# A change to a kernel

A Trainium2 kernel in raw Bass. Each change is traced through the code before it is run; then its result is given, and at the end why.

## The inputs

From the reference program:

~~~python
D_MODEL = 1024
BATCH = 1
SEQ = 256
DEPTH = 2
D_CONF = 512
CONF_KERNEL = 31
D_SHORT = 512
SHORT_KERNEL = 3
D_FF_DENSE = 2816
N_EXPERTS = 8
TOP_K = 2
D_FF_EXPERT = 3584
RMS_EPS = 1e-6
LN_EPS = 1e-5
IN_COLS = 2 * D_CONF + 3 * D_SHORT + 2 * D_MODEL
kernel_name = "hybrid_conformer_shortconv_moe_trunk"
_drawn_inputs = setup_inputs
def setup_inputs(seed: int = 0) -> dict:
    key = jax.random.key(seed)
    keys = iter(jax.random.split(key, 64))
    nrm = lambda shape, scale: jax.random.normal(next(keys), shape, jnp.float32) * scale
    gain = lambda n: 1.0 + nrm((n,), 0.02)
    inp = {"x": nrm((BATCH, SEQ, D_MODEL), 1.0)}
    for l in range(DEPTH):
        p = f"l{l}_"
        inp[p + "norm1"] = gain(D_MODEL)
        inp[p + "w_in"] = nrm((D_MODEL, IN_COLS), D_MODEL ** -0.5)
        inp[p + "conv_a"] = nrm((CONF_KERNEL, D_CONF), CONF_KERNEL ** -0.5)
        inp[p + "conv_a_bias"] = nrm((D_CONF,), 0.02)
        inp[p + "ln_a_g"] = gain(D_CONF)
        inp[p + "ln_a_b"] = nrm((D_CONF,), 0.02)
        inp[p + "w_a"] = nrm((D_CONF, D_MODEL), D_CONF ** -0.5)
        inp[p + "conv_b"] = nrm((SHORT_KERNEL, D_SHORT), SHORT_KERNEL ** -0.5)
        inp[p + "w_b"] = nrm((D_SHORT, D_MODEL), D_SHORT ** -0.5)
        inp[p + "w_o"] = nrm((D_MODEL, D_MODEL), D_MODEL ** -0.5)
        inp[p + "norm2"] = gain(D_MODEL)
        if l % 2 == 0:
            inp[p + "ffn_w1"] = nrm((D_MODEL, D_FF_DENSE), D_MODEL ** -0.5)
            inp[p + "ffn_w3"] = nrm((D_MODEL, D_FF_DENSE), D_MODEL ** -0.5)
            inp[p + "ffn_w2"] = nrm((D_FF_DENSE, D_MODEL), D_FF_DENSE ** -0.5)
        else:
            inp[p + "router"] = nrm((D_MODEL, N_EXPERTS), D_MODEL ** -0.5)
            inp[p + "moe_w1"] = nrm((N_EXPERTS, D_MODEL, D_FF_EXPERT), D_MODEL ** -0.5)
            inp[p + "moe_w3"] = nrm((N_EXPERTS, D_MODEL, D_FF_EXPERT), D_MODEL ** -0.5)
            inp[p + "moe_w2"] = nrm((N_EXPERTS, D_FF_EXPERT, D_MODEL), D_FF_EXPERT ** -0.5)
    inp["final_norm"] = gain(D_MODEL)
    return inp
def setup_inputs(seed=0):
    import zlib
    import numpy as np
    out = dict(_drawn_inputs(seed))
    spreads = {}
    factors = {'l0_ln_a_g': 4.146,
     'l0_ln_a_b': 10.0,
     'l1_conv_a_bias': 4.214,
     'l1_ln_a_g': 13.762,
     'l1_ln_a_b': 64.0,
     'final_norm': 21.239,
     'l0_norm2': 4.213,
     'l1_norm2': 4.19,
     'l1_norm1': 2.965}
    for name, (base, spread) in spreads.items():
        noise = np.random.default_rng([zlib.crc32(name.encode()), seed]).standard_normal(out[name].shape)
        drawn = base * np.exp(spread * noise) if base else spread * noise
        out[name] = __import__('jax').numpy.asarray(drawn.astype(out[name].dtype))
    for name, factor in factors.items():
        out[name] = (out[name] * factor).astype(out[name].dtype)
    return out
~~~

## The kernel

This version passes the check below. Parts that the changes do not touch are left out, as marked.

~~~python
from contextlib import ExitStack
import concourse.bass as bass
from concourse import mybir
F32 = mybir.dt.float32
F32R = mybir.dt.float32r
I32 = mybir.dt.int32
ALU = mybir.AluOpType
ACT = mybir.ActivationFunctionType
AX = mybir.AxisListType
P = 128
BANK = 512
UNIT = 2048
# ... lines 13 to 16 left out
class Unit:
    def __init__(self, fixed, item=0, step=0):
        self.n = item * 42 + step * 6 + fixed
        self.first_round = fixed < SPLIT_SLOTS
        self.first_raw_round = fixed < RAW_SLOTS
        self.raw = fixed % RAW_SLOTS
        self.split = fixed % SPLIT_SLOTS
        self.loads = item * 7 + step + (fixed // RAW_SLOTS + 1)
def trunk(nc, ins, out):
    x_in = ins["x"]
    _, SEQ, D = x_in.shape
    TT = SEQ // P
    KD = D // P
# ... lines 30 to 32 left out
    FD = ins["l0_ffn_w1"].shape[1]
    E, _, FE = ins["l1_moe_w1"].shape
    assert TT == 2 and KD == 8 and NC == 4 and CS == C == BANK and D == 2 * BANK
    MOE_CHUNKS = FE // BANK
    assert MOE_CHUNKS == 7 and FE % BANK == 0
    DENSE_CHUNKS = FD // BANK
    assert FD == DENSE_CHUNKS * BANK + BANK // 2
# ... lines 40 to 43 left out
    U_WA = U_WB + 2
    U_WO = U_WA + 2
    MIX_UNITS = U_WO + 4
    FFN_UNITS = 6 * DENSE_CHUNKS + 3
    LAYER_UNITS = MIX_UNITS + FFN_UNITS
# ... lines 49 to 51 left out
    GDENSE = TT * (DENSE_CHUNKS + 1)
    def rows(w, k):
        return w.rearrange("(k p) n -> p k n", p=P)[:, k[0]:k[1], :]
    def layer_units(l):
        w_in = ins[f"l{l}_w_in"]
        out_ = [rows(w_in, (4 * u, 4 * u + 4))[:, :, c:c + BANK] for c in z_cols for u in range(2)]
        for name, tiles in (("w_b", NC), ("w_a", NC), ("w_o", KD)):
            out_ += [rows(ins[f"l{l}_{name}"], (j, j + 2)) for j in range(0, tiles, 2)]
        return out_
    def dense_units():
        w1, w3, w2 = (ins[f"l0_ffn_{n}"] for n in ("w1", "w3", "w2"))
        out_ = []
        for c in range(DENSE_CHUNKS):
# ... lines 65 to 68 left out
        last = BANK * DENSE_CHUNKS
        out_ += [rows(w, (0, KD))[:, :, last:FD] for w in (w1, w3)]
        out_ += [rows(w2, (4 * DENSE_CHUNKS - 4 + 2 * u, 4 * DENSE_CHUNKS - 2 + 2 * u)) for u in range(2)]
        out_ += [rows(w2, (4 * DENSE_CHUNKS, FD // P))]
# ... lines 73 to 77 left out
    with ExitStack() as ctx:
        def sb(name, shape, dt=F32):
            return ctx.enter_context(nc.sbuf_tensor(name, [P] + shape, dt))
# ... lines 81 to 91 left out
        actT_hi = sb("actT_hi", [KD, SEQ], F32R)
        actT_lo = sb("actT_lo", [KD, SEQ], F32R)
# ... lines 94 to 102 left out
        params = [sb(f"params{l}", [NPAR]) for l in range(2)]
        gain = sb("gain", [D])
        ident = sb("ident", [P])
        mean_of = sb("mean_of", [P])
        ones = sb("ones", [P])
        before = sb("before", [P])
        sumsq = sb("sumsq", [10])
        rstd = sb("rstd", [10])
# ... lines 111 to 118 stand in the diff
        logits = sb("logits", [TT, E])
        pair_gt = sb("pair_gt", [TT, E, E])
        pair_eq = sb("pair_eq", [TT, E, E])
        rank = sb("rank", [TT, E])
        chosen = sb("chosen", [TT, E])
        top = sb("top", [TT])
        prob = sb("prob", [TT, E])
        total = sb("total", [TT])
# ... lines 127 to 142 left out
        ps = ctx.enter_context(nc.psum_tensor("ps", [P, 8, BANK], F32))
# ... lines 144 to 148 left out
        x_landed = [sem(f"x_landed{t}") for t in range(2)]
# ... lines 150 to 190 left out
        x_ready = sem("x_ready")
        dve_step = sem("dve_step")
# ... lines 193 to 197 left out
        router_hi_ready = sem("router_hi_ready")
        router_ready = sem("router_ready")
        logits_done = sem("logits_done")
# ... lines 201 to 204 left out
        items_ready = sem("items_ready")
# ... lines 206 to 221 left out
        RESIDUALS = 3
        scatter_banks = ((2, 3), (5, 7))
        block = ctx.enter_context(nc.Block())
        def moe_unit(kind, i, c, u):
            if kind != "down":
                at = u + (0 if kind == "w1" else 2)
                return Unit(MOE0 + at, i) if isinstance(c, int) and c == 0 else Unit(MOE0 - 2 + at, i, c)
            if isinstance(c, int) and c == MOE_CHUNKS:
                return Unit(MOE0 + 6 * MOE_CHUNKS - 2 + u, i)
            return Unit(MOE0 + 2 + u, i, c)
        def items_of(eng):
            eng.wait_ge(items_ready, 1)
# ... lines 234 to 246 left out
        def load_gain(eng, k):
            if k:
                eng.wait_ge(h_ready, 2 * k)
            eng.dma_start(gain[:, :], norms[k].rearrange("(a d) -> a d", a=1).to_broadcast([P, D])
                          ).then_inc(gain_landed if k else first_gain_landed, 16)
        @block.sync
        def _(eng):
            def load(u, src):
                if not u.first_raw_round:
                    eng.wait_ge(unit_lo, u.n - (RAW_SLOTS - 1))
                k = src.shape[1]
# ... lines 258 to 269 stand in the diff
                        for u in range(2):
                            cols = slice(0, BANK) if isinstance(c, int) else bass.ds(c * BANK, BANK)
                            load(moe_unit(kind, i, c, u), w[e, :, 4 * u:4 * u + 4, cols])
                def down(c):
                    for u in range(2):
                        load(moe_unit("down", i, c, u), moe_down[e, :, bass.ds(4 * (c - 1) + 2 * u, 2), :])
                up(0)
                with eng.Fori(1, MOE_CHUNKS) as c:
# ... lines 278 to 292 left out
        def _(eng):
            step = [0]
            def done(ins_):
                step[0] += 1
                ins_.then_inc(pool_step, 1)
                eng.wait_ge(pool_step, step[0])
# ... lines 299 to 324 left out
            with nc.allow_non_contiguous_dma(reason="the router's rows are eight floats"):
                eng.dma_start(router[:, :, :], ins["l1_router"].rearrange("(k p) e -> p k e", p=P)
                              ).then_inc(router_landed, 16)
            for l in range(2):
                load_gain(eng, 2 * l + 1)
                if l:
                    eng.wait_ge(lnsilu_ready, NC * l)
                for n in range(ACT_TAPS):
                    c = DVE_TILES + n % (NC - DVE_TILES)
                    acc = conv_a[:, c, :]
                    if n < NC - DVE_TILES:
                        eng.wait_ge(tap_ready, ACT_TAPS * l + n + 1)
                        eng.tensor_scalar(acc, tap(n), params[l][:, BIAS + c:BIAS + c + 1], None,
                                          ALU.add).then_inc(tap_added, 1)
                    else:
                        eng.wait_ge(tap_added, ACT_TAPS * l + n + 1 - (NC - DVE_TILES))
                        eng.wait_ge(tap_ready, ACT_TAPS * l + n + 1)
                        eng.tensor_tensor(acc, acc, tap(n), ALU.add).then_inc(tap_added, 1)
                load_gain(eng, 2 * l + 2)
        @block.scalar
        def _(eng):
            def hi(u):
                eng.wait_ge(raw_landed[u.raw], u.loads * 16)
                if not u.first_round:
                    eng.wait_ge(unit_done, u.n - (SPLIT_SLOTS - 1))
                nc.scalar.activation(w_hi[u.split][:, :], raw[u.raw][:, :], ACT.Copy).then_inc(unit_hi, 1)
            def norm(k, t):
                if k == 0:
                    eng.wait_ge(x_landed[t], 16)
                elif k < 4:
                    eng.wait_ge(x_ready, 4 * (k - 1) + 2 * t + 2)
                nc.scalar.activation(h[:, t, :], x[:, t, :], ACT.Square, scale=float(D) ** -0.5,
                                     accum_out=sumsq[:, 2 * k + t:2 * k + t + 1]).then_inc(sumsq_ready, 1)
            def transposed_hi(r, t):
                eng.wait_ge(tT_done, 2 * r + t + 1)
                for b in range(2):
                    nc.scalar.activation(actT_hi[:, 4 * b:4 * b + 4, P * t:P * t + P],
                                         ps[:, 4 + 2 * t + b, :].rearrange("p (k n) -> p k n", k=4),
                                         ACT.Copy).then_inc(tT_hi, 1)
            def norm_block(k, r, m):
                norm(k, 0)
                hi(Unit(m + 1))
                transposed_hi(r, 0)
                norm(k, 1)
                transposed_hi(r, 1)
                hi(Unit(m + 2))
            def chunk_banks(k):
                return 2 * (k % 3)
            def from_z(l, k, func, dst, ready, free=None):
                eng.wait_ge(unit_done, LAYER_UNITS * l + 2 * k + 2)
                if free is not None:
                    eng.wait_ge(*free)
                for t in range(TT):
                    last = nc.scalar.activation(dst(t), ps[:, chunk_banks(k) + t, :], func)
                    if ready is not gate_ready or t == TT - 1:
                        last.then_inc(ready, 1)
            def mixer(l):
                U = LAYER_UNITS * l
                made = [0]
                def taps(count):
                    for n in range(made[0], min(made[0] + count, ACT_TAPS)):
# ... lines 386 to 391 left out
                        nc.scalar.activation(tap(n), convin_a[:, c, k:k + SEQ], ACT.Copy,
                                             scale=params[l][:, k * NC + c:k * NC + c + 1]).then_inc(tap_ready, 1)
                        made[0] = n + 1
                for j in range(3, 6):
                    hi(Unit(U + j))
                from_z(l, A_GATE, ACT.Sigmoid, lambda t: gates[:, t, BANK:2 * BANK], sig_ready,
                       (g_ready, GDENSE) if l else None)
                hi(Unit(U + 6))
                if l == 0:
                    for m in range(2):
                        eng.wait_ge(paramsT_done, m + 1)
                        nc.scalar.activation(params[m][:, :], ps[:, 6 + m, 0:NPAR], ACT.Copy).then_inc(params_ready, 1)
                hi(Unit(U + 7))
                from_z(l, S_C, ACT.Copy, lambda t: gates[:, t, 0:BANK], c_ready)
                for t in range(TT):
# ... lines 407 to 411 left out
                    nc.scalar.activation(convin_a[:, :, KA - 1 + P * t:KA - 1 + P * t + P],
                                         ps[:, 6 + t, :].rearrange("p (c n) -> p c n", c=NC),
                                         ACT.Copy).then_inc(convin_a_ready, 1)
                for j in range(8, 12):
                    hi(Unit(U + j))
                    taps(TAPS_PER_UNIT)
                from_z(l, S_B, ACT.Copy, lambda t: b_tok[:, t, :], b_ready)
                for t in range(TT):
# ... lines 420 to 422 left out
                    nc.scalar.activation(convin_b[:, :, KB - 1 + P * t:KB - 1 + P * t + P],
                                         ps[:, 6 + t, :].rearrange("p (c n) -> p c n", c=NC),
                                         ACT.Copy).then_inc(convin_b_ready, 1)
                for k in range(G0, NZ - 1):
                    for j in range(2):
                        hi(Unit(U + 2 * k + 2 + j))
# ... lines 429 to 434 left out
                nc.scalar.activation(branch_hi[1][:, :, :], conv_b[:, :, :], ACT.Copy).then_inc(branch_hi_ready[1], 1)
                hi(Unit(U + U_WB))
# ... lines 437 to 440 left out
                hi(Unit(U + U_WB + 1))
# ... lines 442 to 446 left out
                hi(Unit(U + U_WA))
# ... lines 448 to 454 left out
                nc.scalar.activation(branch_hi[0][:, :, :].rearrange("p c n -> p (c n)"), act,
                                     ACT.Copy).then_inc(branch_hi_ready[0], 1)
                hi(Unit(U + U_WA + 1))
                hi(Unit(U + U_WO))
                transposed_hi(3 * l + 1, 0)
                hi(Unit(U + U_WO + 1))
                hi(Unit(U + U_WO + 2))
                transposed_hi(3 * l + 1, 1)
                hi(Unit(U + U_WO + 3))
            def chunk_silu(done_n, g, nt, width):
                eng.wait_ge(unit_done, done_n)
                if not (isinstance(g, int) and g == 0):
                    eng.wait_ge(g_ready, g)
                for t in range(nt):
                    nc.scalar.activation(silu[:, t, 0:width], ps[:, 4 + t, 0:width], ACT.Silu).then_inc(silu_ready, 1)
            def gT_high(g, nt, width):
                for t in range(nt):
                    eng.wait_ge(gT_done, g + t + 1)
                    k = width // P
                    nc.scalar.activation(gT_hi[:, 0:k, P * t:P * t + P],
                                         ps[:, 4 + t, 0:width].rearrange("p (k n) -> p k n", k=k),
                                         ACT.Copy).then_inc(gT_hi_ready, 1)
            def dense():
                F = MIX_UNITS
                hi(Unit(F + 3))
                chunk_silu(F + 2, 0, TT, BANK)
                for c in range(1, DENSE_CHUNKS):
                    b = F + 6 * c - 2
                    for j in range(4):
                        hi(Unit(b + j))
                    chunk_silu(b + 2, TT * c, TT, BANK)
                    hi(Unit(b + 4))
                    gT_high(TT * (c - 1), TT, BANK)
                    hi(Unit(b + 5))
                b = F + 6 * DENSE_CHUNKS - 2
                hi(Unit(b))
                hi(Unit(b + 1))
                chunk_silu(b + 1, TT * DENSE_CHUNKS, TT, BANK // 2)
                hi(Unit(b + 2))
                gT_high(TT * (DENSE_CHUNKS - 1), TT, BANK)
                hi(Unit(b + 3))
# ... lines 496 to 509 stand in the diff
            hi(Unit(LAYER_UNITS))
            norm_block(2, 3, LAYER_UNITS)
            mixer(1)
            hi(Unit(MOE0))
            norm_block(3, 5, MOE0)
            eng.wait_ge(shifted_ready, 1)
            nc.scalar.activation(prob[:, :, :], logits[:, :, :], ACT.Exp).then_inc(exp_ready, 1)
            def up(i, c, skip=0):
                units = [moe_unit(kind, i, c, u) for kind in ("w1", "w3") for u in range(2)]
                for u in units[skip:]:
                    hi(u)
                chunk_silu(units[1].n + 1, i * MOE_CHUNKS + (c + GDENSE), 1, BANK)
            def gathered_hi(i):
                for b in range(2):
                    eng.wait_ge(gather_done, i * 2 + b + 1)
                    nc.scalar.activation(actT_hi[:, 4 * b:4 * b + 4, 0:P],
                                         ps[:, 2 + b, :].rearrange("p (k n) -> p k n", k=4),
                                         ACT.Copy).then_inc(hsel_hi_ready, 1)
            def copy_y(i):
                eng.wait_ge(unit_done, moe_unit("down", i, MOE_CHUNKS, 1).n + 1)
                for b in range(2):
                    nc.scalar.activation(y_sb[:, b, :], ps[:, b, :], ACT.Copy).then_inc(y_copied, 1)
# ... lines 532 to 534 left out
            def body(i, following):
                def chunk(c):
                    up(i, c)
                    hi(moe_unit("down", i, c, 0))
                    gT_high(i * MOE_CHUNKS + (c + (GDENSE - 1)), 1, BANK)
                    hi(moe_unit("down", i, c, 1))
                chunk(1)
                eng.wait_ge(selT_done, i + 1)
                nc.scalar.activation(selT[:, :], ps[:, 5, 0:SEQ], ACT.Copy).then_inc(selT_ready, 1)
                with eng.Fori(2, MOE_CHUNKS) as c:
                    chunk(c)
                hi(moe_unit("down", i, MOE_CHUNKS, 0))
                gT_high(i * MOE_CHUNKS + (MOE_CHUNKS + GDENSE - 1), 1, BANK)
                if following is None:
                    hi(moe_unit("down", i, MOE_CHUNKS, 1))
                    copy_y(i)
                else:
                    j = following()[0]
                    hi(moe_unit("down", i, MOE_CHUNKS, 1))
                    gathered_hi(j)
                    for u in range(2):
                        hi(moe_unit("w1", j, 0, u))
                    copy_y(i)
                    up(j, 0, 2)
            n = for_items(eng, start, body, 3)
            eng.wait_ge(x_ready, n * 4 + 4 * RESIDUALS)
            for t in range(TT):
                norm(4, t)
        @block.vector
        def _(eng):
            step = [0]
            def done(ins_):
                step[0] += 1
                ins_.then_inc(dve_step, 1)
                eng.wait_ge(dve_step, step[0])
            def lo(u):
                eng.wait_ge(raw_landed[u.raw], u.loads * 16)
                eng.wait_ge(unit_hi, u.n + 1)
                nc.vector.tensor_tensor(w_lo[u.split][:, :], raw[u.raw][:, :], w_hi[u.split][:, :],
                                        ALU.subtract).then_inc(unit_lo, 1)
            def norm(k, t):
                s = 2 * k + t
                eng.wait_ge(sumsq_ready, s + 1)
                a, y, w = (m[:, s:s + 1] for m in (sumsq, rstd, newton))
                done(nc.vector.tensor_scalar(a, a, RMS_EPS, 0.5, ALU.add, ALU.mult))
                done(nc.vector.tensor_scalar(y.bitcast(I32), a.bitcast(I32), -0.5, float(0x5F3759DF - (1 << 22)),
                                             ALU.mult, ALU.add))
                for n in range(3):
                    done(nc.vector.scalar_tensor_tensor(out=w, in0=y, scalar=a, in1=y, op0=ALU.mult, op1=ALU.mult))
                    if n < 2:
                        done(nc.vector.scalar_tensor_tensor(out=y, in0=w, scalar=-1.5, in1=y, op0=ALU.add, op1=ALU.mult))
                done(nc.vector.tensor_scalar(w, w, -1.0, 1.5, ALU.mult, ALU.add))
                done(nc.vector.tensor_tensor(y, y, w, ALU.mult))
                eng.wait_ge(*((gain_landed, 16 * k) if k else (first_gain_landed, 16)))
                nc.vector.scalar_tensor_tensor(out=h[:, t, :], in0=x[:, t, :], scalar=rstd[:, s:s + 1],
                                               in1=gain[:, :], op0=ALU.mult, op1=ALU.mult).then_inc(h_ready, 1)
            def residual(q, t, end):
# ... lines 592 to 595 left out
                for b in range(2):
                    part = x[:, t, BANK * b:BANK * (b + 1)]
                    nc.vector.tensor_tensor(part, part, ps[:, 2 * t + b, :], ALU.add).then_inc(x_ready, 1)
            def transposed_lo(r, t):
                for b in range(2):
                    eng.wait_ge(tT_hi, 4 * r + 2 * t + b + 1)
                    part = slice(4 * b, 4 * b + 4), slice(P * t, P * t + P)
                    nc.vector.tensor_tensor(actT_lo[:, part[0], part[1]],
                                            ps[:, 4 + 2 * t + b, :].rearrange("p (k n) -> p k n", k=4),
                                            actT_hi[:, part[0], part[1]], ALU.subtract).then_inc(tT_lo, 1)
            def norm_block(k, r, m):
                residual(k - 1, 0, m)
                norm(k, 0)
                residual(k - 1, 1, m)
                transposed_lo(r, 0)
                norm(k, 1)
                lo(Unit(m + 1))
                transposed_lo(r, 1)
                lo(Unit(m + 2))
            def mixer(l):
                U = LAYER_UNITS * l
                par = params[l]
                def product(k, dst, tmp, tmp_ready, ready):
                    eng.wait_ge(unit_done, U + 2 * k + 2)
# ... lines 620 to 625 left out
                def conv_taps(n):
                    for _ in range(min(n, len(taps))):
# ... lines 628 to 635 left out
                        if k == 0:
                            ins_ = nc.vector.tensor_scalar(conv_a[:, c, :], src, w, par[:, BIAS + c:BIAS + c + 1],
                                                           ALU.mult, ALU.add)
                        else:
                            ins_ = nc.vector.scalar_tensor_tensor(out=conv_a[:, c, :], in0=src, scalar=w,
                                                                  in1=conv_a[:, c, :], op0=ALU.mult, op1=ALU.add)
# ... lines 642 to 644 left out
                for j in range(3, 6):
                    lo(Unit(U + j))
                product(A_VAL, a_tok, gates[:, :, BANK:2 * BANK], sig_ready, a_ready)
                for j in range(6, 9):
                    lo(Unit(U + j))
                conv_taps(8)
                lo(Unit(U + 9))
                product(S_X, v_tok, gates[:, :, 0:BANK], c_ready, v_ready)
                conv_taps(6)
                for j in range(10, U_WB):
                    lo(Unit(U + j))
                    conv_taps(6 if j < 14 else 10)
                    if j == 14:
                        eng.wait_ge(convin_b_ready, TT * (l + 1))
                        for k in range(KB):
                            for c in range(NC):
# ... lines 661 to 664 left out
                                else:
                                    eng.wait_ge(conv_b_dve, NC * (KB * l + k - 1) + c + 1)
                                    ins_ = nc.vector.scalar_tensor_tensor(out=conv_b[:, c, :], in0=src, scalar=w,
                                                                          in1=conv_b[:, c, :], op0=ALU.mult, op1=ALU.add)
# ... lines 669 to 676 left out
                lo(Unit(U + U_WB))
# ... lines 678 to 685 left out
                lo(Unit(U + U_WB + 1))
# ... lines 687 to 692 left out
                lo(Unit(U + U_WA))
                eng.wait_ge(branch_hi_ready[0], l + 1)
                nc.vector.tensor_tensor(branch_lo[0][:, :, :].rearrange("p c n -> p (c n)"),
                                        v_tok[:, :, :].rearrange("p t n -> p (t n)"),
                                        branch_hi[0][:, :, :].rearrange("p c n -> p (c n)"),
                                        ALU.subtract).then_inc(branch_lo_ready[0], 1)
                lo(Unit(U + U_WA + 1))
                eng.wait_ge(unit_done, U + U_WA)
                eng.wait_ge(gate_ready, 4 * (l + 1))
                for t in range(TT):
# ... lines 703 to 709 stand in the diff
                    else:
                        eng.wait_ge(unit_done, U + U_WO)
                    for b in range(2):
                        ga = gates[:, t, BANK * b:BANK * (b + 1)]
# ... lines 714 to 719 stand in the diff
                transposed_lo(3 * l + 1, 1)
                lo(Unit(U + U_WO + 3))
            def chunk_g(done_n, g, nt, width):
                eng.wait_ge(unit_done, done_n)
                for t in range(nt):
                    eng.wait_ge(silu_ready, g + t + 1)
                    nc.vector.tensor_tensor(g_tok[:, t, 0:width], ps[:, 6 + t, 0:width], silu[:, t, 0:width],
                                            ALU.mult).then_inc(g_ready, 1)
            def gT_low(g, nt, width):
                k = width // P
                for t in range(nt):
                    eng.wait_ge(gT_hi_ready, g + t + 1)
                    nc.vector.tensor_tensor(gT_lo[:, 0:k, P * t:P * t + P],
                                            ps[:, 4 + t, 0:width].rearrange("p (k n) -> p k n", k=k),
# ... lines 734 to 744 stand in the diff
                    chunk_g(b + 4, TT * c, TT, BANK)
                b = F + 6 * DENSE_CHUNKS - 2
                for j in range(3):
                    lo(Unit(b + j))
                gT_low(TT * (DENSE_CHUNKS - 1), TT, BANK)
                lo(Unit(b + 3))
                chunk_g(b + 2, TT * DENSE_CHUNKS, TT, BANK // 2)
                lo(Unit(b + 4))
# ... lines 753 to 763 stand in the diff
                    done(v.tensor_tensor(pair_gt[:, t], pair_gt[:, t], pair_eq[:, t], ALU.add))
                    done(v.tensor_reduce(rank[:, t, :], pair_gt[:, t], AX.X, ALU.add))
                v.tensor_scalar(chosen[:, :, :], rank[:, :, :], 1.5, None, ALU.is_lt).then_inc(chosen_ready, 1)
                done(v.tensor_reduce(top[:, :], logits[:, :, :], AX.X, ALU.max))
                v.tensor_tensor(logits[:, :, :], logits[:, :, :],
                                top[:, :].rearrange("p (t a) -> p t a", a=1).to_broadcast([P, TT, E]),
                                ALU.subtract).then_inc(shifted_ready, 1)
                eng.wait_ge(chosen_ready, 1)
                eng.wait_ge(exp_ready, 1)
                done(v.tensor_tensor(prob[:, :, :], prob[:, :, :], chosen[:, :, :], ALU.mult))
                done(v.tensor_reduce(total[:, :], prob[:, :, :], AX.X, ALU.add))
                done(v.reciprocal(total[:, :], total[:, :]))
                done(v.tensor_tensor(route[:, :, TT:2 * TT].rearrange("p e t -> p t e"), prob[:, :, :],
                                     total[:, :].rearrange("p (t a) -> p t a", a=1).to_broadcast([P, TT, E]), ALU.mult))
                eng.wait_ge(count_done, 1)
                counts = ps[:, 5, :]
# ... lines 780 to 785 stand in the diff
                done(v.tensor_reduce(over_before[:, :], over_pairs[:, :, :], AX.X, ALU.add))
                done(v.tensor_tensor(over_index[:, :], over[:, :], iota_e[:, :], ALU.mult))
                done(v.tensor_tensor(over_pairs[:, :, :],
                                     iota_e[:, :].rearrange("p (e a) -> p e a", a=1).to_broadcast([P, E, E]),
                                     over_before[:, :].rearrange("p (a j) -> p a j", a=1).to_broadcast([P, E, E]),
                                     ALU.is_equal))
                done(v.tensor_tensor(over_pairs[:, :, :], over_pairs[:, :, :],
                                     over_index[:, :].rearrange("p (a j) -> p a j", a=1).to_broadcast([P, E, E]), ALU.mult))
                done(v.tensor_reduce(items_f[:, 1 + E:1 + 2 * E], over_pairs[:, :, :], AX.X, ALU.add))
                done(v.tensor_copy(items_f[:, 1:1 + E], iota_e[:, :]))
                done(v.tensor_reduce(items_f[:, 0:1], over[:, :], AX.X, ALU.add))
                done(v.tensor_scalar(items_f[:, 0:1], items_f[:, 0:1], float(E), None, ALU.add))
                v.tensor_copy(items[:, :], items_f[:, :]).then_inc(items_ready, 1)
            def select(i, e, group, read_by=None):
                if i is not e:
                    e = eng.value_load(items[0:1, bass.ds(i + 1, 1)], min_val=0, max_val=E - 1)
                if read_by is not None:
# ... lines 803 to 806 left out
                if read_by is not None:
# ... lines 808 to 817 left out
            def add_back(i, t):
                eng.wait_ge(cur_ready, i * 2 + 2)
                for b in range(2):
                    eng.wait_ge(scatter_done, i * 4 + 2 * t + b + 1)
                    part = x[:, t, BANK * b:BANK * (b + 1)]
                    nc.vector.scalar_tensor_tensor(out=part, in0=ps[:, scatter_banks[t][b], :],
                                                   scalar=cur_weight[:, t:t + 1], in1=part,
                                                   op0=ALU.mult, op1=ALU.add).then_inc(x_ready, 1)
            def up(i, c, skip=0, last=4):
                units = [moe_unit(kind, i, c, u) for kind in ("w1", "w3") for u in range(2)]
                for u in units[skip:last]:
                    lo(u)
# ... lines 830 to 835 stand in the diff
                for u in range(2):
                    lo(moe_unit("w1", i, 1, u))
                chunk_g(n, i * MOE_CHUNKS + GDENSE, 1, BANK)
            def body(i, following):
                def chunk(c, ahead=0):
                    n = up(i, c, ahead)
                    lo(moe_unit("down", i, c, 0))
                    gT_low(i * MOE_CHUNKS + (c + (GDENSE - 1)), 1, BANK)
                    lo(moe_unit("down", i, c, 1))
                    chunk_g(n, i * MOE_CHUNKS + (c + GDENSE), 1, BANK)
                chunk(1, 2)
                eng.wait_ge(x_ready, i * 4 + 4 * RESIDUALS)
                nc.vector.tensor_copy(cur_weight[:, :], cur[:, TT:2 * TT]).then_inc(cur_ready, 1)
                if following is not None:
# ... lines 850 to 852 left out
                lo(moe_unit("down", i, MOE_CHUNKS, 0))
                gT_low(i * MOE_CHUNKS + (MOE_CHUNKS + GDENSE - 1), 1, BANK)
                if following is None:
                    lo(moe_unit("down", i, MOE_CHUNKS, 1))
                    for t in range(TT):
                        add_back(i, t)
                else:
                    j = following()[0]
                    lo(moe_unit("down", i, MOE_CHUNKS, 1))
                    gathered_lo(j)
                    up(j, 0, 0, 3)
                    add_back(i, 0)
# ... lines 865 to 880 stand in the diff
            dense()
            lo(Unit(LAYER_UNITS))
            norm_block(2, 3, LAYER_UNITS)
            mixer(1)
            lo(Unit(MOE0))
            norm_block(3, 5, MOE0)
            routing()
            for_items(eng, start, body, 3)
            for t in range(TT):
                norm(4, t)
        @block.tensor
        def _(eng):
            mm = nc.tensor.matmul
            def product(dst, act, w, start, stop):
                (act_hi, act_lo), (wh, wl) = act, w
                mm(dst, act_hi, wh, start=start, stop=False)
                mm(dst, act_hi, wl, start=False, stop=False)
                return mm(dst, act_lo, wh, start=False, stop=stop)
# ... lines 899 to 904 left out
            def up_by_tile(n, r, bank):
                transposes(r, 0, h_ready, norm_of(r) * TT + 1)
                for t in range(TT):
                    for j in range(2):
                        u = Unit(n + j)
                        if j == 0:
                            eng.wait_ge(tT_lo, 4 * r + 2 * t + 2)
                        eng.wait_ge(unit_lo, u.n + 1)
                        for q in range(4):
                            last = product(ps[:, bank + t, :], stationary(act, 4 * j + q, t),
                                           weights(u, BANK * q, BANK * (q + 1)),
                                           start=(j == 0 and q == 0), stop=(j == 1 and q == 3))
                        if t == TT - 1:
# ... lines 918 to 927 stand in the diff
                                       start=(j == 0 and q == 0), stop=(k * j + q == KD - 1))
                last.then_inc(unit_done, 1)
            def norm_of(r):
                return {0: 0, 2: 1, 3: 2, 5: 3}[r]
            def transposes(r, t, ready, value):
                eng.wait_ge(ready, value)
                for k in range(KD):
                    last = nc.tensor.transpose(ps[:, 4 + 2 * t + k // 4, P * (k % 4):P * (k % 4) + P],
# ... lines 936 to 943 left out
            def mixer(l):
                U = LAYER_UNITS * l
                def z(k):
                    for j in range(2):
                        up_unit(Unit(U + 2 * k + j), j, 2 * (k % 3), TT)
                up_by_tile(U, 3 * l, 0)
# ... lines 950 to 971 left out
                up_unit(Unit(U + 2 * NZ - 2), 0, 2 * ((NZ - 1) % 3), TT)
# ... lines 973 to 975 left out
                for c in range(NC):
                    last = mm(ps[:, 6, 0:SEQ], mean_of[:, :], conv_a[:, c, :], start=(c == 0), stop=(c == NC - 1))
                last.then_inc(mean_done, 1)
                up_unit(Unit(U + 2 * NZ - 1), 1, 2 * ((NZ - 1) % 3), TT)
                eng.wait_ge(squares_ready, l + 1)
                for c in range(NC):
                    last = mm(ps[:, 7, 0:SEQ], mean_of[:, :],
# ... lines 983 to 988 left out
                for j in range(2):
                    u = Unit(U + U_WB + j)
# ... lines 991 to 1001 left out
                for t in range(TT):
                    for j in range(2):
                        if t and j:
                            transposes(3 * l + 1, 0, merged_ready, TT * l + 1)
                        last = down_tile(U + U_WA + j, branch[0], 2 * j, t, 4, j == 0, j == 1)
# ... lines 1007 to 1011 left out
                for t, j in ((0, 0), (0, 1), (0, 2), (1, 0), (1, 1), (0, 3), (1, 2), (1, 3)):
# ... lines 1013 to 1016 left out
                    last = down_tile(U + U_WO + j, act, 2 * j, t, 0, j == 0, j == 3)
# ... lines 1018 to 1021 left out
            def down_tile(n, left, k0, t, bank, first, final):
                u = Unit(n)
                eng.wait_ge(unit_lo, n + 1)
                for q in range(2):
                    for b in range(2):
                        last = product(ps[:, bank + 2 * t + b, :], stationary(left, k0 + q, t),
# ... lines 1028 to 1030 left out
            def g_transposes(g, nt, width, silu_count):
                if silu_count is not None:
                    eng.wait_ge(silu_ready, silu_count)
                for t in range(nt):
                    eng.wait_ge(g_ready, g + t + 1)
                    for k in range(width // P):
                        last = nc.tensor.transpose(ps[:, 4 + t, P * k:P * k + P], g_tok[:, t, P * k:P * k + P], ident[:, :])
                    last.then_inc(gT_done, 1)
            def dense():
                F = MIX_UNITS
                up_by_tile(F, 2, 4)
                for j in range(2):
                    up_unit(Unit(F + 2 + j), j, 6, TT)
                for c in range(1, DENSE_CHUNKS):
                    b = F + 6 * c - 2
                    for j in range(2):
                        up_unit(Unit(b + j), j, 4, TT)
                    eng.wait_ge(g_ready, TT * c)
                    up_unit(Unit(b + 2), 0, 6, TT)
                    g_transposes(TT * (c - 1), TT, BANK, TT * (c + 1))
                    up_unit(Unit(b + 3), 1, 6, TT)
                    eng.wait_ge(gT_lo_ready, TT * c)
                    dense_down(b + 4, c == 1, False)
# ... lines 1054 to 1061 stand in the diff
                for t in range(TT):
                    last = down_tile(b + 3, gT, 2, t, 0, False, False)
                    if t:
                        last.then_inc(unit_done, 1)
                    eng.wait_ge(gT_lo_ready, TT * DENSE_CHUNKS + t + 1)
                    down_tile(b + 4, gT, 0, t, 0, False, True).then_inc(unit_done if t else res_tile0_done, 1)
            def dense_down(n, first, final, count=2):
                for j in range(count):
                    u = Unit(n + j)
# ... lines 1071 to 1074 left out
                                last = product(ps[:, 2 * t + b, :], stationary(gT, 2 * j + q, t),
                                               weights(u, D * q + BANK * b, D * q + BANK * (b + 1)),
                                               start=first and j == 0 and q == 0, stop=final)
                    last.then_inc(unit_done, 1)
            def routing():
                transposes(5, 0, h_ready, 3 * TT + 1)
                eng.wait_ge(router_ready, 1)
                for t in range(TT):
# ... lines 1083 to 1091 stand in the diff
                eng.wait_ge(chosen_ready, 1)
                counts = ps[:, 5, :]
                mm(counts[:, 0:E], before[:, :], chosen[:, 0, :], start=True, stop=True)
                mm(counts[:, E:2 * E], ones[:, :], chosen[:, 0, :], start=True, stop=False)
                mm(counts[:, E:2 * E], before[:, :], chosen[:, 1, :], start=False, stop=True)
                mm(counts[:, 2 * E:3 * E], ones[:, :], chosen[:, 0, :], start=True, stop=False)
                mm(counts[:, 2 * E:3 * E], ones[:, :], chosen[:, 1, :], start=False, stop=True).then_inc(count_done, 1)
            def gather(i, b):
                if b == 0:
                    eng.wait_ge(sel_ready, i * TT + TT)
                for k in range(4 * b, 4 * b + 4):
                    for t in range(TT):
                        last = mm(ps[:, 2 + b, P * (k % 4):P * (k % 4) + P], h[:, t, P * k:P * k + P], sel[:, t, :],
# ... lines 1105 to 1120 left out
            def up_w1(i, c):
                for j in range(2):
                    up_unit(moe_unit("w1", i, c, j), j, 4, 1)
            def up_w3(i, c):
                eng.wait_ge(g_ready, g_of(i, c))
                up_unit(moe_unit("w3", i, c, 0), 0, 6, 1)
                if not isinstance(c, int) or c:
                    g_transposes(g_of(i, c) - 1, 1, BANK, g_of(i, c) + 1)
                up_unit(moe_unit("w3", i, c, 1), 1, 6, 1)
            def scatter(i):
                eng.wait_ge(selT_ready, i + 1)
                for t in range(TT):
                    for b in range(2):
                        if t == 0:
                            eng.wait_ge(y_copied, i * 2 + b + 1)
                        mm(ps[:, scatter_banks[t][b], :], selT[:, P * t:P * t + P], y_sb[:, b, :],
                           start=True, stop=True).then_inc(scatter_done, 1)
            def start(i, prepared):
                gather(i, 0)
                gather(i, 1)
# ... lines 1141 to 1146 stand in the diff
                eng.wait_ge(x_ready, i * 4 + 4 * RESIDUALS)
                for t in range(TT):
                    last = nc.tensor.transpose(ps[:, 5, P * t:P * t + P], sel[:, t, :], ident[:, :])
                last.then_inc(selT_done, 1)
                down(i, 1, True)
                with eng.Fori(2, MOE_CHUNKS) as c:
                    up_w1(i, c)
                    up_w3(i, c)
                    down(i, c, False)
                if following is None:
                    g_transposes(g_of(i, MOE_CHUNKS - 1), 1, BANK, None)
                    down(i, MOE_CHUNKS, False, True)
                    scatter(i)
                else:
                    j = following()[0]
                    g_transposes(g_of(i, MOE_CHUNKS - 1), 1, BANK, None)
# ... lines 1163 to 1190 left out
~~~

## The check

Each version is built for the chip and then run in the instruction-level simulator with its race detector on. The run must end, and the outputs must be finite and agree with the reference within bounds. A version can fail by a data race, a semaphore race, a deadlock, NaN or inf, wrong values, a read of memory that it has not written, or a refusal by the build. The simulator fills memory that was never written with NaN and refuses most reads of bytes that still belong to an earlier tile.

## Change 1, to the kernel above

~~~diff
--- before.py
+++ after.py
@@ -111,8 +111,7 @@
         newton = sb("newton", [10])
         ln_eps = sb("ln_eps", [1])
         router = sb("router", [KD, E])
-        router_hi = sb("router_hi", [KD, E], F32R)
-        router_lo = sb("router_lo", [KD, E], F32R)
+        router_parts = sb("router_parts", [KD, 2, E], F32R)
         earlier = sb("earlier", [E, E])
         iota_e = sb("iota_e", [E])
         iota_s = sb("iota_s", [SEQ])
@@ -258,12 +257,12 @@
                 dst = raw[u.raw][:, 0:k * src.shape[2]].rearrange("p (k n) -> p k n", k=k)
                 eng.dma_start(dst, src).then_inc(raw_landed[u.raw], 16)
             x_rows = x_in.rearrange("b (t p) d -> p (b t) d", p=P)
-            for t in range(TT):
-                eng.dma_start(x[:, t, :], x_rows[:, t, :]).then_inc(x_landed[t], 16)
-                if t == 0:
-                    load_gain(eng, 0)
+            eng.dma_start(x[:, 0, :], x_rows[:, 0, :]).then_inc(x_landed[0], 16)
+            load_gain(eng, 0)
             for n, src in enumerate(static_units):
                 load(Unit(n), src)
+                if n == 0:
+                    eng.dma_start(x[:, 1, :], x_rows[:, 1, :]).then_inc(x_landed[1], 16)
             def item(i, e):
                 def up(c):
                     for w, kind in zip(moe_up, ("w1", "w3")):
@@ -496,14 +495,15 @@
                 hi(Unit(b + 4))
                 gT_high(TT * DENSE_CHUNKS, TT, BANK // 2)
             norm(0, 0)
+            hi(Unit(0))
+            transposed_hi(0, 0)
             norm(0, 1)
-            hi(Unit(0))
-            for t in range(TT):
-                transposed_hi(0, t)
-                hi(Unit(t + 1))
+            hi(Unit(1))
+            transposed_hi(0, 1)
+            hi(Unit(2))
             mixer(0)
             eng.wait_ge(router_landed, 16)
-            nc.scalar.activation(router_hi[:, :, :], router[:, :, :], ACT.Copy).then_inc(router_hi_ready, 1)
+            nc.scalar.activation(router_parts[:, :, 0, :], router[:, :, :], ACT.Copy).then_inc(router_hi_ready, 1)
             hi(Unit(MIX_UNITS))
             norm_block(1, 2, MIX_UNITS)
             dense()
@@ -703,7 +703,6 @@
                     for b in range(2):
                         done(nc.vector.tensor_tensor(h[:, t, BANK * b:BANK * (b + 1)], ps[:, 2 * t + b, :],
                                                      gates[:, t, D + BANK * b:D + BANK * (b + 1)], ALU.mult))
-                lo(Unit(U + U_WO))
                 for t in range(TT):
                     if t == 0:
                         eng.wait_ge(ya_tile0_done, l + 1)
@@ -714,6 +713,7 @@
                         done(nc.vector.tensor_tensor(ga, ps[:, 4 + 2 * t + b, :], ga, ALU.mult))
                     nc.vector.tensor_tensor(h[:, t, :], h[:, t, :], gates[:, t, 0:D], ALU.add).then_inc(merged_ready, 1)
                     if t == 0:
+                        lo(Unit(U + U_WO))
                         transposed_lo(3 * l + 1, 0)
                         lo(Unit(U + U_WO + 1))
                 lo(Unit(U + U_WO + 2))
@@ -734,11 +734,12 @@
                                             gT_hi[:, 0:k, P * t:P * t + P], ALU.subtract).then_inc(gT_lo_ready, 1)
             def dense():
                 F = MIX_UNITS
-                lo(Unit(F + 3))
+                for j in range(3, 6):
+                    lo(Unit(F + j))
                 chunk_g(F + 4, 0, TT, BANK)
                 for c in range(1, DENSE_CHUNKS):
                     b = F + 6 * c - 2
-                    for j in range(5):
+                    for j in range(2 if c == 1 else 0, 5):
                         lo(Unit(b + j))
                     gT_low(TT * (c - 1), TT, BANK)
                     lo(Unit(b + 5))
@@ -753,11 +754,13 @@
                 gT_low(TT * DENSE_CHUNKS, TT, BANK // 2)
             def routing():
                 v = nc.vector
-                eng.wait_ge(logits_done, TT)
-                done(v.tensor_copy(logits[:, :, :], ps[:, 4, 0:TT * E].rearrange("p (t e) -> p t e", t=TT)))
                 one = logits[:, :, :].rearrange("p t (e a) -> p t e a", a=1).to_broadcast([P, TT, E, E])
                 other = logits[:, :, :].rearrange("p t (a j) -> p t a j", a=1).to_broadcast([P, TT, E, E])
                 for t in range(TT):
+                    eng.wait_ge(logits_done, t + 1)
+                    parts = ps[:, 4, 2 * E * t:2 * E * (t + 1)]
+                    done(v.tensor_copy(logits[:, t, :], parts[:, E:2 * E]))
+                    done(v.tensor_tensor(logits[:, t, :], parts[:, 0:E], logits[:, t, :], ALU.add))
                     done(v.tensor_tensor(pair_gt[:, t], other[:, t], one[:, t], ALU.is_gt))
                     done(v.tensor_tensor(pair_eq[:, t], other[:, t], one[:, t], ALU.is_equal))
                     done(v.tensor_tensor(pair_eq[:, t], pair_eq[:, t], earlier[:, :, :], ALU.mult))
@@ -780,6 +783,9 @@
                 done(v.scalar_tensor_tensor(out=place[:, :, :], in0=counts[:, 0:TT * E].rearrange("p (t e) -> p t e", t=TT),
                                             scalar=1.0, in1=chosen[:, :, :], op0=ALU.add, op1=ALU.mult))
                 done(v.tensor_scalar(route[:, :, 0:TT].rearrange("p e t -> p t e"), place[:, :, :], -1.0, None, ALU.add))
+            def overflow():
+                v = nc.vector
+                counts = ps[:, 5, :]
                 done(v.tensor_scalar(over[:, :], counts[:, TT * E:TT * E + E], float(P) + 0.5, None, ALU.is_gt))
                 over_j = over[:, :].rearrange("p (a j) -> p a j", a=1).to_broadcast([P, E, E])
                 done(v.tensor_tensor(over_pairs[:, :, :], over_j, earlier[:, :, :], ALU.mult))
@@ -830,6 +836,8 @@
                 return units[3].n + 1
             def start(i, prepared):
                 select(i, i if isinstance(i, int) else None, 0 if isinstance(i, int) else 1)
+                if isinstance(i, int):
+                    overflow()
                 gathered_lo(i)
                 first_g(i, up(i, 0, prepared))
             def first_g(i, n):
@@ -865,16 +873,17 @@
                     n = up(j, 0, 3)
                     add_back(i, 1)
                     first_g(j, n)
-            for t in range(TT):
-                norm(0, t)
+            norm(0, 0)
             lo(Unit(0))
-            for t in range(TT):
-                transposed_lo(0, t)
-                lo(Unit(t + 1))
+            transposed_lo(0, 0)
+            norm(0, 1)
+            lo(Unit(1))
+            transposed_lo(0, 1)
+            lo(Unit(2))
             mixer(0)
             eng.wait_ge(router_landed, 16)
             eng.wait_ge(router_hi_ready, 1)
-            nc.vector.tensor_tensor(router_lo[:, :, :], router[:, :, :], router_hi[:, :, :],
+            nc.vector.tensor_tensor(router_parts[:, :, 1, :], router[:, :, :], router_parts[:, :, 0, :],
                                     ALU.subtract).then_inc(router_ready, 1)
             lo(Unit(MIX_UNITS))
             norm_block(1, 2, MIX_UNITS)
@@ -918,10 +927,12 @@
                             last.then_inc(unit_done, 1)
                         elif j == 0:
                             transposes(r, 1, h_ready, norm_of(r) * TT + 2)
-            def up_unit(u, j, bank, nt, width=BANK):
+            def up_unit(u, j, bank, nt, width=BANK, halfway=None):
                 eng.wait_ge(unit_lo, u.n + 1)
                 k = UNIT // width
                 for q in range(k):
+                    if halfway is not None and q == k // 2:
+                        halfway()
                     for t in range(nt):
                         last = product(ps[:, bank + t, 0:width], stationary(act, k * j + q, t),
                                        weights(u, width * q, width * (q + 1)),
@@ -1054,8 +1065,8 @@
                 b = F + 6 * DENSE_CHUNKS - 2
                 up_unit(Unit(b), 0, 4, TT, BANK // 2)
                 eng.wait_ge(g_ready, TT * DENSE_CHUNKS)
-                up_unit(Unit(b + 1), 0, 6, TT, BANK // 2)
-                g_transposes(TT * (DENSE_CHUNKS - 1), TT, BANK, TT * (DENSE_CHUNKS + 1))
+                up_unit(Unit(b + 1), 0, 6, TT, BANK // 2,
+                        lambda: g_transposes(TT * (DENSE_CHUNKS - 1), TT, BANK, TT * (DENSE_CHUNKS + 1)))
                 eng.wait_ge(gT_lo_ready, TT * DENSE_CHUNKS)
                 dense_down(b + 2, False, False, 1)
                 g_transposes(TT * DENSE_CHUNKS, TT, BANK // 2, None)
@@ -1083,9 +1094,9 @@
                     eng.wait_ge(tT_lo, 4 * 5 + 2 * t + 2)
                     for k in range(KD):
                         for a, left in enumerate((actT_hi, actT_lo)):
-                            for b, right in enumerate((router_hi, router_lo)):
-                                last = mm(ps[:, 4, E * t:E * t + E], left[:, k, P * t:P * t + P], right[:, k, :],
-                                          start=(k == a == b == 0), stop=(k == KD - 1 and a == b == 1))
+                            last = mm(ps[:, 4, 2 * E * t:2 * E * (t + 1)], left[:, k, P * t:P * t + P],
+                                      router_parts[:, k, :, :].rearrange("p a e -> p (a e)"),
+                                      start=(k == a == 0), stop=(k == KD - 1 and a == 1))
                     last.then_inc(logits_done, 1)
                     if t == 0:
                         transposes(5, 1, h_ready, 3 * TT + 2)
@@ -1141,6 +1152,8 @@
                 eng.wait_ge(hsel_lo_ready, i * 2 + 2)
                 up_w1(i, 0)
                 up_w3(i, 0)
+                if isinstance(i, int):
+                    eng.wait_ge(items_ready, 1)
             def body(i, following):
                 up_w1(i, 1)
                 up_w3(i, 1)
~~~

### Trace

1. The diff, in order.
   - `router_hi` and `router_lo` merge into `router_parts` [KD, 2, E], F32R.
   - Sync loads x tile 1 after unit 0.
   - ACT and DVE interleave the opening norms, units 0 to 2 and the transposed copies.
   - `lo(Unit(U + U_WO))` moves after the first merge.
   - Dense `lo` of F+4 and F+5 moves before the first `chunk_g`.
   - `routing` waits on `logits_done` per tile and adds two halves of PSUM bank 4.
   - The overflow arithmetic moves into DVE `start`; PE gains an `items_ready` wait.
   - `up_unit` gains `halfway`, used at the dense tail.
   - The router matmuls become 16 columns wide.

2. Router operand. ACT writes `router_parts[:, :, 0, :]` and increments `router_hi_ready`. DVE waits for it, writes `[:, :, 1, :]` and increments `router_ready`, which PE waits on. Each k is read as 2*8 = 16 adjacent elements, so the `(a e)` view is contiguous. All bytes are written before the first read. F32R on both matmul operands is kept.

3. Start of the program. Sync issues x0, gain, unit 0, x1; unit 0 is in the first raw round, so `load` does not wait. DVE `norm(0,0)` needs sumsq 1. `lo(Unit(0))` needs `unit_hi` 1, which ACT raises next. `transposed_lo(0,0)` needs `tT_hi` 2, after PE's `transposes(0,0)` at `h_ready` 1. PE's tile 0, j=0 needs `tT_lo` 2 and `unit_lo` 1. It then transposes tile 1 at `h_ready` 2, which DVE `norm(0,1)` supplies without needing PE. Then `unit_lo` 2 comes from `lo(Unit(1))`. There is no cycle.

4. `U_WO`. Does PE need this unit before the merge? Its W_A loop uses only `U_WA` units, and `transposes(3l+1, 0, merged_ready, ...)` needs the merge, not `U_WO`. The DVE reads of banks 0 to 3 into `h` still precede `lo(U_WO)`, so the W_O writes to bank 0 onward stay behind them. Closed.

5. Dense start, F = MIX_UNITS. DVE does F+3, F+4, F+5, then `chunk_g`. At c=1, b=F+4 and j runs 2 to 4, giving F+6 to F+8, then F+9; no unit is lost or repeated. For c=2 the range is 0 to 4 again. Could PE now overwrite banks 4 and 5 with unit F+4 before ACT's silu reads them? `unit_lo` F+5 needs `unit_hi` F+5, and ACT's `hi(Unit(b))` follows `chunk_silu(F + 2, ...)`. The Trainium skill's PSUM page says the ScalarE queue is strict FIFO, so that increment stands behind the silu reads. Banks 6 and 7 are guarded by `eng.wait_ge(g_ready, TT * c)`. Closed.

6. Dense tail. Width 256 gives k = 2048/256 = 8, so `halfway` runs at q=4. The transposes write banks 4 and 5, and the open accumulation is in 6 and 7, so the start flags do not meet. They wait for `silu_ready` TT*(DENSE_CHUNKS+1); ACT's silu needs `unit_done` b+1, which is unit b alone, already incremented. The final `chunk_g` needs b+2, after the transposes have read `g_tok`. Closed.

7. Overflow. DVE reads `counts` in bank 5 later than before. PE's gather uses banks 2 and 3, `up_w1` bank 4, `up_w3` bank 6. The next bank 5 write is the `selT` transpose in `body`, behind the new `eng.wait_ge(items_ready, 1)`. For integer i, `select` takes e = i and does not load `items`. Does DVE wait on `items_ready` before its own `start`? That depends on the left-out body of `for_items`, where `items_of` is called; it is not decided here.

8. Logit values. For t=0 columns 0 to 15, for t=1 columns 16 to 31. `start=(k == a == 0)` holds on the first matmul and `stop` on the last. `parts[:, E:2 * E]` is copied, then `parts[:, 0:E]` added, with one PSUM input per instruction. The sum keeps all four hi/lo products. The values are right if the accesses are ordered.

9. Are they ordered? PE's trip t=0 ends with `last.then_inc(logits_done, 1)`, then transposes tile 1 into banks 6 and 7. Its trip t=1 waits `tT_lo` 4*5+2+2 = 24 and writes `ps[:, 4, 16:32]` with sixteen matmuls on all partitions. DVE, in `norm_block(3,5,MOE0)`, raises `tT_lo` to 24 in `transposed_lo(5,1)`, does `lo(Unit(MOE0 + 2))`, and enters `routing`. There it waits only `logits_done` 1 and reads `ps[:, 4, 0:16]`.

10. Does anything else put PE's t=1 matmuls before that read, or after it? `logits_done` 1 comes from tile 0. The `lo` waits for `raw_landed` and `unit_hi`; ACT's `hi` there waits for `unit_done` of an older slot, and unit MOE0 is used by PE only after `routing`. None covers the t=1 group. In the other direction, PE next waits on DVE at `chosen_ready`, after the t=1 matmuls. So a TensorE write and a VectorE read of bank 4, same quadrants, are unordered. The columns are disjoint, but the Trainium skill's PSUM page says that disjoint columns of one bank and quadrant still collide, and asks for a guard by bank. The old `eng.wait_ge(logits_done, TT)` was that guard.

11. Timing softens this. The `lo` of 2048 columns (which first needs ACT's `hi`) stands between `tT_lo` 24 and the read, and may outlast sixteen short matmuls. A detector that judges by overlapping times could miss it; one that judges by ordering would not. The other printed per-tile handovers, such as `ps[:, 6 + t, :]`, `scatter_banks` and `ps[:, 2 + b, :]`, use a separate bank for each increment.

12. Ranking: the bank 4 conflict in `routing` is the one fault the printed lines establish. The overflow move is riskier only through unseen lines, and PE's new wait suggests that the other engines reach `start` before `items_of`. The forecast is a data race on PSUM bank 4, with some chance that the detector compares bytes or times and lets it pass.

Verdict before the run: it fails with a data race (chance of passing: 40 in 100).

### Result

The version failed with a data race.

~~~text
PsumBankConflict: PSUM bank conflict (core 0): DVE READ(ps) and the earlier PE WRITE(ps) both use PSUM bank 4, partitions 0-31, and nothing orders them: the earlier instruction is PE instruction #2328 and engine DVE is only synchronized with PE instructions through #2312.
Prior Instruction I-6293 :  PE Matmult out=[dt.float32@ps_set+2064:[[4096, 128], [1, 16]]] in=[dt.float32r@router_parts_set+112:[[128, 128], [1, 16]], dt.float32r@actT_lo_set+1920:[[2048, 128], [1, 128]]] start_tensor_calc=False stop_tensor_calc=True tile_size=(128, 128) tile_position=(0, 0)  update:S[logits_done]++1
Current Instruction I-3049 : DVE TensorCopy wait:S[logits_done]>=1 out=[dt.float32@logits_set:[[16, 128], [1, 8]]] in=[dt.float32@ps_set+2056:[[4096, 128], [1, 8]]]  update:S[dve_step]++1
~~~

## Trying a fix

Steps 9 and 10 found this: the DVE read at 2056 waits `logits_done` 1, covering PE through #2312; #2328, the last of tile 1's sixteen matmuls, writes bank 4 at 2064. Each tile needs its own bank; 6 is free after tile 1's `tT_lo`.

~~~diff
--- before.py
+++ after.py
@@ -759,5 +759,5 @@
                 for t in range(TT):
                     eng.wait_ge(logits_done, t + 1)
-                    parts = ps[:, 4, 2 * E * t:2 * E * (t + 1)]
+                    parts = ps[:, 4 + 2 * t, 0:2 * E]
                     done(v.tensor_copy(logits[:, t, :], parts[:, E:2 * E]))
                     done(v.tensor_tensor(logits[:, t, :], parts[:, 0:E], logits[:, t, :], ALU.add))
@@ -1095,5 +1095,5 @@
                     for k in range(KD):
                         for a, left in enumerate((actT_hi, actT_lo)):
-                            last = mm(ps[:, 4, 2 * E * t:2 * E * (t + 1)], left[:, k, P * t:P * t + P],
+                            last = mm(ps[:, 4 + 2 * t, 0:2 * E], left[:, k, P * t:P * t + P],
                                       router_parts[:, k, :, :].rearrange("p a e -> p (a e)"),
                                       start=(k == a == 0), stop=(k == KD - 1 and a == 1))
~~~

Tile 0 stays in bank 4 and tile 1 uses bank 6, whose transposed copies are read before `tT_lo` reaches 24. `chosen_ready` follows both logit reads, so later writes to banks 4 and 6 stay behind them. The per-tile wait is kept. The remaining risk is the moved overflow arithmetic: if the left-out `for_items` waits `items_ready` on DVE before `start`, it deadlocks. The PE wait suggests that it does not, so a pass is likely. Chance of passing: 85 in 100.

The patched version passed the check.

The pass confirms that the patch cures the ordering fault and that the moved overflow arithmetic ends in the simulator; the patched version was not run on a chip. The first hunk keeps its per-tile wait, so no part of the change is given up. "Each tile needs its own bank" is too strong: `eng.wait_ge(logits_done, TT)` ahead of the DVE loop would also order the accesses, giving up that early read. The try also misreads #2312: it stands sixteen before #2328, so it comes just before tile 1's sixteen matmuls, at the end of tile 1's transposes, and DVE is ordered after those through `tT_hi`. `logits_done` 1 by itself covers PE only through tile 0's matmuls, which come before those transposes.

## Why change 1 failed

A TensorE write and a VectorE read must be ordered whenever they share a PSUM bank and quadrant, whatever their columns; the rule comes from the Trainium skill's PSUM page. Before the change, `eng.wait_ge(logits_done, TT)` held DVE until both tiles' matmuls were done.

A run on the chip can be harmed: by the same page such a collision raises an error, and the reader mostly gets wrong data. Whether the two would overlap in time was not run.

The trace in hindsight. The forecast was right, by the real cause; steps 9 and 10 decided it.

Step 3's "without needing PE" is too strong: DVE's `norm(0, 1)` stands behind `transposed_lo(0, 0)`, which waits through `tT_hi` for PE's tile 0 transposes. These come earlier on PE, so there is still no cycle.

The doubt in steps 11 and 12 about a detector judging by times or bytes was a guess; the message shows that it judges by ordering and by bank. Step 7 left the overflow move open on the left-out `for_items`; the patched version keeps that move and passes, which settles it for the simulator only.

To carry over. When a wait for all tiles becomes one wait per tile, check that no other engine's access to the PSUM bank and quadrant that the earlier tile's reader uses, such as the next tile's matmuls, is left unordered with that read, even at other columns: order the two, or put them in different banks or quadrants.
